# A change to a kernel

A Trainium2 kernel in raw Bass. Each change is traced through the code before it is run; then its result is given, and at the end why.

## The inputs

From the reference program:

~~~python
D_MODEL = 1024
BATCH = 1
SEQ = 512
DEPTH = 2
GRID_W = 64
CTX_LEN = 256
N_EVEN = (DEPTH + 1) // 2
N_ODD = DEPTH // 2
N_MOD = 6
ATT_WIDTH = D_MODEL // 2
HY_WIDTH = D_MODEL - ATT_WIDTH
ATT_V_DIM = 128
ATT_HEADS = ATT_WIDTH // ATT_V_DIM
ATT_QK_DIM = ATT_V_DIM // 2
Q_COLS = ATT_HEADS * 2 * ATT_QK_DIM
K_COLS = ATT_HEADS * 2 * ATT_QK_DIM
V_COLS = ATT_HEADS * ATT_V_DIM
KV_START = Q_COLS
HY_START = Q_COLS + K_COLS + V_COLS
HY_COLS = 3 * HY_WIDTH
IN_COLS = HY_START + HY_COLS
Q_BLOCK = 128
ROPE_BASE = 10000.0
HY_POS_EMB = 33
HY_FILTER_HIDDEN = 64
HY_SHORT_CONV = 3
HY_DECAY_TARGET = 1e-2
HY_FAST_DECAY_PCT = 0.3
HY_SLOW_DECAY_PCT = 1.5
HY_FILTER_STD = 0.005
POOL_WINDOWS = (2, 4, 8, 16)
POOL_GROUPS = len(POOL_WINDOWS)
POOL_GROUP_DIM = D_MODEL // POOL_GROUPS
D_FF = 4 * D_MODEL
NORM_EPS = 1e-6
SUBLN_EPS = 1e-5
LRU_WIDTH = D_MODEL
LRU_BLOCKS = 8
LRU_BLOCK_W = LRU_WIDTH // LRU_BLOCKS
CONV_W = 4
LRU_C = 8.0
MLA_HEADS = 8
QK_NOPE = 128
QK_ROPE = 64
def setup_inputs(seed=0):
    out = dict(first_inputs(seed))
    for name, value in second_inputs(seed + 1).items():
        if name != "x":
            out[name + "_2"] = value
    return out
def setup_inputs(seed=0):
    import zlib
    import numpy as np
    out = dict(_drawn_inputs(seed))
    spreads = {}
    factors = {'norm1_g': 3.292,
     'mix_b_out': 6.543,
     'lam_q1': 7.462,
     'lam_k1': 3.005,
     'lam_q2': 8.0,
     'lam_k2': 6.724,
     'subln_g': 5.003,
     'hy_conv_b': 8.0,
     'hy_pos_b1': 8.0,
     'hy_freq1': 8.0,
     'hy_pos_b2': 7.807,
     'hy_freq2': 8.0,
     'pool_scale': 4.847,
     'conv_b_2': 4.994,
     'lru_ba_2': 47.095,
     'lru_bx_2': 21.934,
     'q_norm_g_2': 8.0,
     'kv_norm_g_2': 8.0,
     'final_norm_g_2': 26.456}
    for name, (base, spread) in spreads.items():
        noise = np.random.default_rng([zlib.crc32(name.encode()), seed]).standard_normal(out[name].shape)
        drawn = base * np.exp(spread * noise) if base else spread * noise
        out[name] = jnp.asarray(drawn.astype(out[name].dtype))
    for name, factor in factors.items():
        out[name] = (out[name] * factor).astype(out[name].dtype)
    return out
~~~

## The kernel

This version passes the check below. Parts that the changes do not touch are left out, as marked.

~~~python
import math
import numpy as np
import concourse.bass as bass
from concourse import mybir
D, T, C = 1024, 512, 256
P = 128
KD = D // P
FF = 4 * D
F2 = -(-8 * D // (3 * 256)) * 256
SLOT = 2048
RING = 3
ADA_COLS = 384
ADA_N = 6 * D // ADA_COLS
ADA_DEEP = 4
CTX_ADA_N = -(-2 * D // ADA_COLS)
LATE_N = ADA_N - CTX_ADA_N
HALF1 = FF // P // 2
HALF2 = F2 // P // 2
HEADS1, HEADS2 = 4, 8
KEYS1 = T + C
POOL = (2, 4, 8, 16)
PAD = max(POOL) // 2
LAM_INIT = 0.8 - 0.6 * math.exp(-0.3 * 0)
ROUND = 1.5 * 2.0 ** 23
TWO_PI_HI = 6.28125
TWO_PI_MID = float(np.float32(round((2 * math.pi - TWO_PI_HI) * 2 ** 20) / 2 ** 20))
TWO_PI_LO = 2 * math.pi - TWO_PI_HI - TWO_PI_MID
SIN_MAX = 3.1415925
_WIDTHS = [("ada_b0", 48), ("ada_b1", 48), ("ada_b2", 48), ("ada_b3", 48),
           ("norm1_g0", 8), ("norm1_g1", 8), ("norm2_g0", 8), ("norm2_g1", 8),
           ("mix_b_in", 24), ("mix_b_out", 8), ("subln_g", 1), ("lam", 4),
           ("conv_w0", 12), ("conv_w1", 12), ("conv_w2", 12), ("conv_b", 12), ("hy_bias", 4),
           ("pos_b1", 1), ("freq1", 1), ("pos_b2", 1), ("freq2", 1),
           ("pool_scale", 8), ("final_g", 8), ("c", 8), ("c_ctx", 8), ("c_2", 8),
# ... lines 35 to 41 stand in the diff
    VEC[_name] = (_at, _n)
    _at += _n
VEC_N = _at
_MLP1 = [("up", FF // P // 4, 8, 2), ("down", 8, HALF1, 1)] * 2
_FFN2 = [("gateup", HALF2, 8, 2), ("down", 8, HALF2, 1)] * 2
_STAGES = [("q", 2, 8, 2), ("k", 2, 8, 2), ("v", 2, 8, 2), ("hy", 6, 8, 2), ("out", 4, 8, 2)]
_STAGES += _MLP1 + _MLP1
for _l in range(2):
    _STAGES += [("xlru", 4, 8, 2), ("gate_b", 4, 8, 2), ("qkv", 2, 8, 2), ("gate_a", 4, 8, 2),
                ("out2", 4, 8, 2)] + _FFN2
class Stage:
    def __init__(self, index, name, slots, kt, mt):
        self.index, self.name, self.slots, self.kt, self.mt = index, name, slots, kt, mt
        self.outs = {"k": 4, "v": 6, "gateup": 1, "down": 0, "out2": 0}.get(name, mt)
        self.staged = name not in ("gate_b", "qkv", "gate_a", "gateup", "down", "out2")
        self.takes = {"gateup": 1, "down": 1, "out2": 2}.get(name, 0)
# ... lines 58 to 60 left out
def make_stages():
# ... lines 62 to 70 left out
    halves = [(0, CTX_ADA_N + n, n, half) for n in range(LATE_N) for half in range(2)]
    for (i, s), count in zip(((0, 0), (0, 1), (1, 0), (1, 1), (2, 0), (2, 1)) + tuple((3, s) for s in range(5)),
                             (1, 1, 1, 1, 4, 4, 2, 2, 2, 1, 1)):
# ... lines 74 to 86 left out
        for (st, s), (after, t) in zip(section, section[1:]):
# ... lines 88 to 99 left out
        self.sem = ctx.enter_context(nc.semaphore(name))
        self.step, self.raised, self.seen = step, 0, {}
    def next(self, me, n=1):
        self.seen[me.name] = self.seen.get(me.name, 0) + n
        return self.seen[me.name] * self.step
# ... lines 105 to 107 left out
        self.done = Signal(nc, ctx, f"{name}_done")
    def count(self, ins, sig):
        sig.raised += 1
        self.last = (sig, sig.raised)
        return ins
    def own(self):
        sig, n = self.last
        return sig.sem, n * sig.step
def build(nc, a, out):
    from contextlib import ExitStack
    f32, f32r, i32 = mybir.dt.float32, mybir.dt.float32r, mybir.dt.int32
# ... lines 119 to 121 left out
    with ctx:
        base0 = (nc.sbuf_base + 31) // 32 * 32
        total = (nc.sbuf_bytes_remaining - 64) // 4
        ctx.enter_context(nc.sbuf_tensor("slab", [P, total], f32))
        cursor = [base0]
        def place(name, shape, dt=f32, at=None):
            size = 4 * int(np.prod(shape[1:]))
            where = cursor[0] if at is None else at
            if at is None:
                cursor[0] += (size + 31) // 32 * 32
                assert cursor[0] <= base0 + 4 * total, (name, cursor[0])
            return nc.alloc_sbuf_tensor_at(name, list(shape), dt, offset=where)
        h = place("residual", [P, KD, T])
        first_at = cursor[0]
        first_home = place("first_rows", [P, CTX_ADA_N, ADA_COLS])
        xh = place("x_hi", [P, KD, T], f32r, at=first_at)
# ... lines 138 to 140 left out
        xl = place("x_lo", [P, KD, T], f32r, at=xz_at)
        raw_at = cursor[0]
        raw = place("w_raw", [P, RING, SLOT])
        wl = place("w_lo", [P, RING, SLOT], f32r, at=raw_at)
# ... lines 145 to 150 left out
        ada_w = place("ada_w", [P, 2, 4 * ADA_COLS])
        extra = place("extra", [P, 6, T], at=ada_at)
        staging = place("staging", [P, 2, T])
        rstd = place("rstd", [P, T])
        sq = place("squares", [P, 2, T])
        t1 = place("t1", [P, T])
        ones = place("ones", [P, P])
        ident = place("ident", [P, P])
        causal = place("causal", [P, P])
        acc = place("ada_acc", [P, ADA_COLS])
        vec = place("vec", [P, VEC_N])
        mods = place("mods", [P, 2, 48])
        modc = place("mods_ctx", [P, 3 * CTX_ADA_N])
        sc = place("sig_c", [P, 16])
        sc2 = place("silu_c", [P, 8, 2])
        gain = place("gain", [P, 8])
        gainc = place("gain_ctx", [P, 8])
        decay4 = place("lru_decay", [P, 16])
        cols = place("cols", [P, 32])
        sp = place("softplus", [P, 3, 16])
        shift_acc = place("shift_acc", [P, 2 * P])
        shift_out = place("shift_out", [P, 2])
        warm = place("warm", [P, 1])
        eps12 = place("eps12", [P, 1])
        eps_ones = place("eps_ones", [P, P])
        hid_h = place("hidden_hi", [P, 16, T], f32r, at=big_at)
        hid_l = place("hidden_lo", [P, 16, T], f32r, at=big_at + 4 * 16 * T)
        ch = place("ctx_hi", [P, KD, C], f32r, at=small_at)
        cz = place("ctx_mod", [P, KD, C], at=small_at + 4 * KD * C)
        cl = place("ctx_lo", [P, KD, C], f32r, at=small_at + 4 * KD * C)
        lamp, eps6, eps5, lame, neglam, postg = (cols[:, 0:2], cols[:, 2:3], cols[:, 3:4], cols[:, 4:6],
                                                 cols[:, 6:7], cols[:, 7:8])
        fb = cols[:, 8:10]
        sums, rsum = cols[:, 16:20], cols[:, 20:24]
        negmax = cols[:, 12:16]
        rowmax = cols[:, 24:28]
        ps = ctx.enter_context(nc.psum_tensor("psum", [P, 8, T], f32))
        def B(i, n=T):
            return ps[:, i, 0:n]
        def V(name, j=0, n=1, p=P):
            return vec[0:p, VEC[name][0] + j:VEC[name][0] + j + n]
        signals = {}
        def S(name, step=1):
            if name not in signals:
                signals[name] = Signal(nc, ctx, name, step)
            return signals[name]
        def L(name):
            return S(name, 16)
        w_loaded = [L("w_loaded%d" % r) for r in range(RING)]
        w_hi_ready, w_split = S("w_hi_ready"), S("w_split")
        slots = [(st, s) for st in stages for s in range(st.slots)]
        taken, hid_hi_ready = S("taken"), S("hid_hi_ready")
        def acc_of(n):
            return sq[:, 0, 0:ADA_COLS] if n < LATE_N and n % 2 else acc[:, :]
        def ada_place(n):
            return (0, CTX_ADA_N + n) if n < LATE_N else ((n - LATE_N) // ADA_N + 1, (n - LATE_N) % ADA_N)
        slot_done = S("slot_done")
        evacuated = S("evacuated")
# ... lines 209 to 215 stand in the diff
        ada_read, ada_stored = S("ada_read"), S("ada_stored")
        mixed, mlp1, mlp2 = stages[0:5], stages[5:9], stages[9:13]
        apart = (0, 1)
        hybrid = [stages[13:22], stages[22:31]]
        sites = [Site(n, *x) for n, x in enumerate((
            (mlp1[0], (0, 24), True), (mlp2[0], (1, 24), False),
            (hybrid[0][0], (0, 0), False), (hybrid[0][5], (0, 24), True),
            (hybrid[1][0], (1, 0), False), (hybrid[1][5], (1, 24), True)))]
        site_of = {x.g0: x for x in sites}
        merged = sites[2]
        x_used, scaled = S("x_used"), S("scaled")
        part_squared, part_hi = S("part_squared"), S("part_hi")
        sum_added = S("sum_added")
        alone_h, alone_l = hid_h[:, 8:16, :], hid_l[:, 8:16, :]
        def unscaled(site):
# ... lines 231 to 255 left out
        def _(eng):
            me = engines["sync"]
            me.e = eng
            def load(dst, src, sig):
                me.count(eng.dma_start(dst, src).then_inc(L(sig).sem, 16), L(sig))
            def load_first_ada(n):
                b = n % ADA_DEEP
                if n >= ADA_DEEP:
                    eng.wait_ge(ada_cols.sem, n - ADA_DEEP + 1)
                for half in range(2):
                    eng.dma_start(first_w[:, b, half, :], a["ada0"][2 * n + half]).then_inc(first_loaded[b].sem, 16)
            def load_ada(layer, c, n, half):
                if n:
                    eng.wait_ge(ada_read.sem, 2 * n + half - 1)
                eng.dma_start(ada_w[:, half, :], a["ada%d" % layer][2 * c + half]).then_inc(ada_loaded[half].sem, 16)
            def load_slot(st, s):
                g = st.slot0 + s
                if g >= RING:
                    eng.wait_ge(slot_done.sem, g - RING + 1)
                eng.dma_start(raw[:, g % RING, 0:st.floats], a["w%d" % st.index][s]).then_inc(w_loaded[g % RING].sem, 16)
                if g >= 2:
                    before, b = slots[g - 2]
                    for layer, c, n, half in before.ada.get(b, []):
                        load_ada(layer, c, n, half)
            def load_stage(st, first=0):
# ... lines 281 to 287 stand in the diff
                load(h[:, k4, :], a["xT"].rearrange("(k p) t -> p k t", p=P)[:, k4, :], "x_loaded%d" % half)
            load(big[:, 0:4, :].rearrange("p a (b t) -> p (a b) t", t=C),
                 a["ctxT"].rearrange("(k p) t -> p k t", p=P), "ctx_loaded")
            for n in range(1, ADA_DEEP):
                load_first_ada(n)
            load_slot(mixed[0], 0)
            for n in range(ADA_DEEP, CTX_ADA_N):
                load_first_ada(n)
            load_slot(mixed[0], 1)
# ... lines 297 to 302 stand in the diff
                load_stage(st)
            load_slot(mixed[4], 0)
            load_slot(mixed[4], 1)
            eng.wait_ge(S("head1").sem, HEADS1)
            load(big[:, 0:4, :], a["dft_cos"].rearrange("(k p) t -> p k t", p=P), "dft_loaded")
            load(big[:, 4:8, :], a["dft_sin"].rearrange("(k p) t -> p k t", p=P), "dft_loaded")
            load(small[0:33, 6, 0:64], a["pos_w1"], "filter_loaded")
            load(extra[0:33, 0, :], a["pos_z"], "filter_loaded")
            load(small[0:64, 6, 64:128], a["pos_w2"], "filter_loaded")
            load(small[0:64, 4:6, :], a["pos_w3"].rearrange("p (a n) -> p a n", a=2), "filter_loaded")
            load(small[:, 0:4, :], a["decay"].rearrange("(k p) t -> p k t", p=P), "filter_loaded")
            eng.wait_ge(S("taps").sem, 4)
            load(small[:, 4:8, :], a["dft_sin_back"].rearrange("(k p) t -> p k t", p=P), "dft_back_loaded")
            load_stage(mixed[4], 2)
            load_slot(mlp1[0], 0)
            load_slot(mlp1[0], 1)
            load_slot(mlp1[0], 2)
            load_slot(mlp1[0], 3)
            load(small[:, 4, :].bitcast(i32), a["pos2"], "pos2_loaded")
# ... lines 322 to 326 left out
            load(big[:, 8:12, :], a["pool_inv"].rearrange("g p t -> p g t"), "pool_loaded")
            load(big[:, 12:16, :], a["pool_w"].rearrange("p (a n) -> p a n", a=4), "pool_loaded")
            for st in mlp2:
                load_stage(st, 2 if st is mlp2[0] else 0)
            for l in range(2):
# ... lines 332 to 334 left out
                load(small[:, 0:4, :], a["lru_w"][l].rearrange("p (a n) -> p a n", a=4), "lru_loaded")
# ... lines 336 to 339 left out
                for pair in range(HEADS2 // 2):
                    if pair:
                        eng.wait_ge(S("proj_out").sem, 9 * (4 * l + pair))
                    load(w_q, a["w_uq"][l, pair].rearrange("k p n -> p k n"), "proj_loaded")
                    load(w_k, a["w_ukv"][l, pair, :, 0:256], "proj_loaded")
                    load(w_v, a["w_ukv"][l, pair, :, 256:512], "proj_loaded")
# ... lines 346 to 350 left out
            for k in range(KD):
                eng.wait_ge(S("out_ready").sem, k + 1)
                load(out[k * P:(k + 1) * P, :], h[:, k, :], "stored")
            eng.wait_ge(L("stored").sem, 16 * (KD))
        @block.tensor
        def _(eng):
            me = engines["tensor"]
            me.e = eng
            mm = nc.tensor.matmul
# ... lines 360 to 367 left out
            def three(o, w_h, w_l, x_h, x_l, first, last):
                mm(o, w_h, x_h, start=first, stop=False)
                mm(o, w_h, x_l, start=False, stop=False)
                return mm(o, w_l, x_h, start=False, stop=last)
            def slot(st, s, x_h, x_l, wait_k=None, x_read=None):
# ... lines 373 to 377 left out
                if st.name == "v":
                    for o in range(KEYS1 // P):
                        dst = ps[:, 2 * r + (0, 1, 4)[o // 2], (o % 2) * 256:(o % 2) * 256 + 256]
# ... lines 381 to 395 left out
                        if x_read and k < st.kt - 1:
                            ins.then_inc(x_read.sem, 1)
                ins.then_inc(slot_done.sem, 1)
            def next_k(k):
                eng.wait_ge(x_ready.sem, x_ready.next(me))
            def ada_columns(steps):
                if steps:
                    eng.wait_ge(acc_ready.sem, steps[-1] + 1)
                for n in steps:
                    ada_column(n)
            def ada_column(n):
                for j in range(3):
                    at = 3 * (n % 2) + j
                    ins = mm(ps[:, 7, at:at + 1], acc_of(n)[:, j * P:(j + 1) * P], ones[:, 0:1],
                             start=True, stop=True)
                ins.then_inc(ada_cols.sem, 1)
# ... lines 412 to 426 stand in the diff
                if site is merged:
                    mm(B(6), ones[:], t1[:], start=True, stop=False)
                    mm(B(6), eps_ones[:], first_sum, start=False, stop=True)
                    ins = mm(B(5), ones[:], first_sum, start=True, stop=True)
                else:
                    ins = mm(B(6), ones[:], t1[:], start=True, stop=True)
                me.count(ins.then_inc(S("ssq_ready").sem, 1), S("ssq_ready"))
            def shift_columns(site):
                eng.wait_ge(S("shift_summed").sem, site.index + 1)
                for o in range(2):
                    ins = mm(ps[:, 4, o:o + 1], shift_acc[:, o * P:(o + 1) * P], ones[:, 0:1], start=True, stop=True)
                ins.then_inc(S("shift_cols").sem, 1)
            def products(st, x_h, x_l, first_waits=True):
                site = site_of.get(st.slot0)
                for s in range(st.slots):
                    if site and s == 0:
                        def next_part(k):
                            if k == 3:
                                row_sums(site)
                            next_k(k)
                        shift_columns(site)
                        slot(st, s, *unscaled(site), next_part, x_used)
                    else:
                        slot(st, s, x_h, x_l, next_k if s == bool(site) and first_waits else None)
                    ada_columns(st.cols.get(s, ()))
            def mlp(section):
                for n, st in enumerate(section):
                    if st.kt == KD:
                        products(st, xh, xl, first_waits=n == 0)
                    else:
                        products(st, hid_h, hid_l)
            def first_sum_of(n):
                eng.wait_ge(S("sq_summed").sem, S("sq_summed").next(me))
                me.count(mm(B(6, n), ones[:], t1[:, 0:n], start=True, stop=True).then_inc(S("ssq_ready").sem, 1), S("ssq_ready"))
# ... lines 461 to 467 stand in the diff
            turn(0)
            first_ada(2)
            turn(1)
            first_sum_of(C)
            for n in range(3, CTX_ADA_N):
                first_ada(n)
                turn(n - 1)
            me.count(turn(CTX_ADA_N - 1).then_inc(S("ada_turned").sem, 1), S("ada_turned"))
            products(mixed[0], xh, xl)
            products(mixed[1], xh, xl)
            products(mixed[2], xh, xl, False)
            products(mixed[3], xh, xl, False)
            def scores1(n):
                hd, q = steps1[n]
                for c in range(2):
                    eng.wait_ge(S("exp1").sem, max(0, 2 * (n - 1) + c + 1))
                    r = slice(64 * c, 64 * c + 64)
                    mm(ps[:, 2 * c, :], big[r, hd, q * P:(q + 1) * P], KT1[r, hd, 0:T], start=True, stop=True)
# ... lines 486 to 491 stand in the diff
                for j in range(KEYS1 // P):
                    ins = mm(B(6), big[:, 10 + j, hd * P:(hd + 1) * P], small[:, j, :], start=j == 0, stop=j == 5)
                me.count(ins.then_inc(S("values1").sem, 1), S("values1"))
            def osum1():
                eng.wait_ge(S("osq1").sem, S("osq1").next(me))
                me.count(mm(B(7), ones[:], sq[:, 0, :], start=True, stop=True).then_inc(S("osum1").sem, 1), S("osum1"))
            scores1(0)
            for n, (hd, q) in enumerate(steps1):
                if n + 1 < len(steps1):
                    scores1(n + 1)
                if hd and q == 0:
                    values1(hd - 1)
                if hd and q == 1:
                    osum1()
                eng.wait_ge(S("weights1").sem, S("weights1").next(me))
                eng.wait_ge(S("turned1").sem, max(0, n))
                for j in range(KEYS1 // P):
                    ins = nc.tensor.transpose(ps[:, 4 + j // 4, (j % 4) * P:(j % 4 + 1) * P],
                                              rows1(n)[:, j * P:(j + 1) * P], ident[:])
# ... lines 511 to 513 left out
            eng.wait_ge(L("filter_loaded").sem, L("filter_loaded").next(me, 5))
            eng.wait_ge(S("head1").sem, HEADS1)
            me.count(mm(ps[0:64, 0, :], small[0:33, 6, 0:64], extra[0:33, 0, :], start=True, stop=True).then_inc(S("pos_out").sem, 1), S("pos_out"))
            eng.wait_ge(S("sines").sem, S("sines").next(me))
            me.count(mm(ps[0:64, 1, :], small[0:64, 6, 64:128], extra[0:64, 1, :], start=True, stop=True).then_inc(S("pos_out").sem, 1), S("pos_out"))
            eng.wait_ge(S("sines").sem, S("sines").next(me))
            for t in range(4):
                eng.wait_ge(S("taps_used").sem, max(0, t - 1))
                for half in range(2):
                    ins = mm(B(2 + 2 * (t % 2) + half), extra[0:64, 2, t * P:(t + 1) * P], small[0:64, 4 + half, :],
                             start=True, stop=True)
                me.count(ins.then_inc(S("taps").sem, 1), S("taps"))
            for j in range(4):
                eng.wait_ge(S("u_turned").sem, max(0, j - 1))
                for t in range(4):
                    ins = nc.tensor.transpose(ps[:, 6 + j % 2, t * P:(t + 1) * P], big[:, 20 + j, t * P:(t + 1) * P], ident[:])
                me.count(ins.then_inc(S("u_turns").sem, 1), S("u_turns"))
            eng.wait_ge(L("dft_loaded").sem, L("dft_loaded").next(me, 2))
            eng.wait_ge(S("taps_used").sem, 4)
            eng.wait_ge(S("u_turned").sem, 4)
            for t in range(4):
                ins = mm(ps[0:1, 6, :], big[:, 4 + t, 0:1], big[:, 8 + t, :], start=t == 0, stop=t == 3)
            me.count(ins.then_inc(S("nyquist").sem, 1), S("nyquist"))
            for n in range(16):
                which, part, f = n // 8, n // 4 % 2, n % 4
                eng.wait_ge(S("spectrum_out").sem, max(0, n - 3))
                for t in range(4):
                    src = small[:, t, :] if which else big[:, 8 + 4 * part + t, :]
                    ins = mm(B(n % 4), big[:, 4 * part + t, f * P:(f + 1) * P], src, start=t == 0, stop=t == 3)
                me.count(ins.then_inc(S("spectrum").sem, 1), S("spectrum"))
            eng.wait_ge(L("dft_back_loaded").sem, L("dft_back_loaded").next(me))
            for f in range(4):
                eng.wait_ge(S("product_ready").sem, S("product_ready").next(me))
                for j in range(4):
                    mm(B(4 + j), big[:, 8 + f, j * P:(j + 1) * P], big[:, f, :], start=f == 0, stop=False)
                    ins = mm(B(4 + j), big[:, 12 + f, j * P:(j + 1) * P], small[:, 4 + f, :], start=False, stop=f == 3)
# ... lines 550 to 554 left out
            eng.wait_ge(L("pool_loaded").sem, L("pool_loaded").next(me, 2))
            for n in range(KD):
# ... lines 557 to 559 left out
                for k in range(2):
                    at = (2 * g + k) * 256 + m * P
                    ins = mm(B(5 + n % 2), big[:, 12 + at // T, at % T:at % T + P], big[:, 2 * g + k, :],
# ... lines 563 to 565 left out
            for l in range(2):
                products(hybrid[l][0], xh, xl)
                eng.wait_ge(L("lru_loaded").sem, L("lru_loaded").next(me))
                gates = [(st, s) for st in hybrid[l][1:4] for s in range(st.slots)]
                for n, (st, s) in enumerate(gates):
                    if n < KD:
# ... lines 572 to 575 left out
                        mm(B(bank), LRU_W[:, t, :], big[:, t, :], start=True, stop=True)
                        mm(B(bank + 1), LRU_W[:, 8 + t, :], big[:, t, :], start=True, stop=True).then_inc(S("gates_out").sem, 1)
                    if n == KD:
                        eng.wait_ge(S("latents_squared").sem, l + 1)
                        for k in range(2):
                            mm(B(4), ones[:], sq[:, k, :], start=k == 0, stop=k == 1)
                        mm(B(5), ones[:], latent2, start=True, stop=True).then_inc(S("latents_summed").sem, 1)
# ... lines 583 to 585 left out
                def proj2(pair, o):
                    if o == 0:
                        eng.wait_ge(L("proj_loaded").sem, L("proj_loaded").next(me, 3))
# ... lines 589 to 591 left out
                    if o < 3:
                        for k in range(2):
                            ins = mm(B(count % 2), w_q[:, k, o * P:(o + 1) * P], big[:, 24 + k, :],
                                     start=k == 0, stop=k == 1)
                    elif o < 5:
                        ins = mm(B(count % 2), w_k[:, (o - 3) * P:(o - 2) * P], big[:, 26, :], start=True, stop=True)
                    else:
                        t = o - 5
                        ins = mm(B(count % 2, 256), big[:, 26, t * P:(t + 1) * P], w_v, start=True, stop=True)
                    me.count(ins.then_inc(S("proj_out").sem, 1), S("proj_out"))
                def scores2(i):
# ... lines 603 to 610 left out
                    mm(dst, qk[hd][:, q * P:keys], qk[3 + hd][:, 0:keys], start=True, stop=False)
                    mm(dst, qk[2][rows, q * P:keys], big[rows, 27, 0:keys], start=False, stop=True).then_inc(S("scores2").sem, 1)
                def values2(hd):
# ... lines 614 to 618 left out
                    for j in range(4):
                        ins = mm(ps[:, 7, j * P:T], v2[:, j, hd % 2 * P:(hd % 2 + 1) * P], extra[:, j, j * P:T],
# ... lines 621 to 627 left out
                for i in range(steps2):
# ... lines 629 to 639 left out
                    for j in range(q + 1):
                        ins = nc.tensor.transpose(ps[:, 5 + n % 2, j * P:(j + 1) * P],
                                                  exp_rows[n % 3][:, j * P:(j + 1) * P], ident[:])
# ... lines 643 to 648 left out
        def _(eng):
# ... lines 650 to 652 left out
            def norm_root(tiles, n, width, eps, loaded):
                added = S("sq_added").seen.get("scalar", 0)
                eng.wait_ge(S("ssq_ready").sem, S("ssq_ready").seen.get("scalar", 0))
                for k, x in enumerate(tiles):
                    if k in loaded:
                        eng.wait_ge(L(loaded[k]).sem, 16)
# ... lines 659 to 737 left out
            def angle_sine(st, s):
                if st is mlp1[1] and s in (2, 4):
                    eng.wait_ge(S("angles2").sem, S("angles2").next(me))
                    at = small[:, 5 if s == 2 else 6, :]
                    me.count(act(at, at, ACT.Sin).then_inc(S("sines2").sem, 1), S("sines2"))
# ... lines 743 to 775 left out
            eng.wait_ge(L("vec_loaded").sem, L("vec_loaded").next(me))
# ... lines 777 to 784 left out
            me.count(act(lame, ps[:, 6, 0:2], ACT.Exp).then_inc(S("lam_exp").sem, 1), S("lam_exp"))
# ... lines 786 to 798 left out
            stage(mixed[2], lambda s, o, r, dst: act(
                dst[:, 0:256], ps[:, 2 * r + (0, 1, 4)[o // 2], (o % 2) * 256:(o % 2) * 256 + 256], ACT.Copy))
            stage(mixed[3], lambda s, o, r, dst: act(dst, B(2 * r + o), ident_f, bias=V("mix_b_in", 12 + 2 * s + o)))
            def exps1(n):
                for c in range(2):
# ... lines 804 to 810 left out
                    me.count(act(dst, ps[:, 2 * c:2 * c + 2, :].rearrange("p a t -> p (a t)")[:, 0:KEYS1],
# ... lines 812 to 824 left out
            for n, (hd, q) in enumerate(steps1):
# ... lines 826 to 830 left out
                me.count(act(small[:, 0:6, q * P:(q + 1) * P],
                                        ps[:, 4:6, :].rearrange("p a t -> p (a t)")[:, 0:KEYS1].rearrange("p (j t) -> p j t", t=P),
# ... lines 833 to 851 left out
            me.count(act(sq[0:1, 0, :], ps[0:1, 6, :], ACT.Copy, scale=V("dft_scale", p=1)).then_inc(S("nyquist_read").sem, 1), S("nyquist_read"))
            eng.wait_ge(*me.own())
            for n in range(16):
# ... lines 855 to 859 left out
                elif f == 0:
                    ins = act(dst, B(n % 4), ACT.Copy, scale=V("dft_scale"))
# ... lines 862 to 968 left out
        def _(eng):
            me = engines["vector"]
            me.e = eng
            v = nc.vector
            def inverse_root(n=T):
                eng.wait_ge(S("root_ready").sem, S("root_ready").next(me))
                me.count(v.reciprocal(rstd[:, 0:n], rstd[:, 0:n]).then_inc(me.done.sem, 1), me.done)
                eng.wait_ge(*me.own())
            def summed(tiles, n):
                for k in range(tiles):
                    eng.wait_ge(S("sq_ready").sem, S("sq_ready").next(me))
                    if k:
                        sig = S("sq_added")
                        me.count(v.tensor_tensor(t1[:, 0:n], t1[:, 0:n], sq[:, k % 2, 0:n], ALU.add).then_inc(sig.sem, 1), sig)
                        eng.wait_ge(*me.own())
# ... lines 984 to 990 stand in the diff
                    me.count(v.tensor_tensor(o, x, rstd[:, 0:n], ALU.mult).then_inc(me.done.sem, 1), me.done)
                eng.wait_ge(*me.own())
                root_free()
            def modulated(tiles, g, shift, x_h, x_l):
                def low(k):
                    eng.wait_ge(S("hi_ready").sem, S("hi_ready").next(me))
                    me.count(v.tensor_tensor(x_l[k], tiles[k], x_h[k].bitcast(f32), ALU.subtract).then_inc(x_ready.sem, 1), x_ready)
                    eng.wait_ge(*me.own())
                for k, x in enumerate(tiles):
                    me.count(v.tensor_scalar(x, x, g[:, k:k + 1], shift[:, k:k + 1], ALU.mult, ALU.add).then_inc(S("y_ready").sem, 1), S("y_ready"))
                    eng.wait_ge(*me.own())
                    if k >= 1:
                        low(k - 1)
                low(len(tiles) - 1)
            def split_norm(tiles, n, g, shift, x_h, x_l):
# ... lines 1006 to 1047 left out
            def scale_tiles(site):
# ... lines 1049 to 1051 left out
                me.count(v.tensor_copy(shift_out[:], ps[:, 4, 0:2]).then_inc(me.done.sem, 1), me.done)
# ... lines 1053 to 1116 left out
            def ada_products(layer, n, half):
                c = sc2[:, :, 0] if layer < 2 else V("c_2", 0, 8)
                eng.wait_ge(ada_loaded[half].sem, 16 * (n + 1))
                for k in range(4):
                    w = ada_w[:, half, k * ADA_COLS:(k + 1) * ADA_COLS]
                    kk, to = 4 * half + k, acc_of(n)
                    if kk == 0:
                        ins = v.tensor_scalar(to, w, c[:, 0:1], None, ALU.mult)
                    else:
                        ins = v.scalar_tensor_tensor(to, w, c[:, kk:kk + 1], to, ALU.mult, ALU.add)
# ... lines 1127 to 1134 left out
            def ada_store(layer, c, n):
                at = 3 * (n % 2)
                me.count(v.tensor_tensor(mods[:, layer % 2, 3 * c:3 * c + 3], ps[:, 7, at:at + 3], V("ada_b%d" % layer, 3 * c, 3),
                                         ALU.add).then_inc(ada_stored.sem, 1), ada_stored)
            def modulation(st, s):
                if s in st.cols:
                    eng.wait_ge(ada_cols.sem, CTX_ADA_N + st.cols[s][-1] + 1)
# ... lines 1142 to 1145 left out
            def rotary2(st, s):
                if st is mlp1[1] and s == 1:
                    eng.wait_ge(L("pos2_loaded").sem, L("pos2_loaded").next(me))
# ... lines 1149 to 1219 left out
                    eng.wait_ge(slot_done.sem, g + 1)
                    for o in range(2):
                        m = 2 * s + o
                        me.count(v.scalar_tensor_tensor(h[:, m, :], B(2 * r + o), mods[:, l, 16 + m:17 + m], h[:, m, :],
                                                        ALU.mult, ALU.add).then_inc(taken.sem, 1), taken)
                        eng.wait_ge(*me.own())
                    for o in range(2):
                        part_sum(2 * s + o, site)
            def gains(dst, scale, g=None):
                if g is None:
                    me.count(v.tensor_scalar(dst, scale, 1.0, None, ALU.add).then_inc(me.done.sem, 1), me.done)
                    eng.wait_ge(*me.own())
                else:
                    me.count(v.scalar_tensor_tensor(dst, scale, 1.0, g, ALU.add, ALU.mult).then_inc(me.done.sem, 1), me.done)
                    eng.wait_ge(*me.own())
            h_tiles = [h[:, k, :] for k in range(KD)]
# ... lines 1236 to 1241 stand in the diff
            eng.wait_ge(*me.own())
            me.count(v.memset(eps5, 1e-5).then_inc(me.done.sem, 1), me.done)
            eng.wait_ge(*me.own())
            me.count(v.memset(eps12[:], 1e-12).then_inc(me.done.sem, 1), me.done)
            eng.wait_ge(*me.own())
            me.count(v.memset(eps_ones[:], 1e-6).then_inc(me.done.sem, 1), me.done)
            eng.wait_ge(*me.own())
            eng.wait_ge(L("vec_loaded").sem, L("vec_loaded").next(me))
            me.count(v.tensor_tensor(lamp[0:64, :], V("lam", 0, 4, 64).rearrange("p (a b) -> p a b", b=2)[:, :, 0],
                                                     V("lam", 0, 4, 64).rearrange("p (a b) -> p a b", b=2)[:, :, 1], ALU.mult).then_inc(S("consts_ready").sem, 1), S("consts_ready"))
            eng.wait_ge(*me.own())
            ap = V("ap0", 0, 16)
            me.count(v.tensor_scalar(sp[:, 2, :], ap, -1.0, None, ALU.mult).then_inc(me.done.sem, 1), me.done)
            eng.wait_ge(*me.own())
            me.count(v.tensor_tensor(sp[:, 1, :], sp[:, 2, :], ap, ALU.max).then_inc(S("sp_abs").sem, 1), S("sp_abs"))
            eng.wait_ge(*me.own())
            eng.wait_ge(S("sig_c").sem, S("sig_c").next(me))
            me.count(v.tensor_tensor(sc2[:, :, 0], sc[:, 0:8], V("c", 0, 8), ALU.mult).then_inc(me.done.sem, 1), me.done)
            eng.wait_ge(*me.own())
            me.count(v.tensor_tensor(sc2[:, :, 1], sc[:, 8:16], V("c_ctx", 0, 8), ALU.mult).then_inc(S("silu_ready").sem, 1), S("silu_ready"))
# ... lines 1262 to 1310 left out
            turned = ps[:, 7, 8:8 + 6 * CTX_ADA_N].rearrange("p (m b) -> p m b", b=2)
            me.count(v.tensor_tensor(mods[:, 0, 0:3 * CTX_ADA_N], turned[:, :, 0], V("ada_b0", 0, 3 * CTX_ADA_N), ALU.add).then_inc(me.done.sem, 1), me.done)
# ... lines 1313 to 1316 left out
            me.count(v.tensor_tensor(modc[:], turned[:, :, 1], V("ada_b0", 0, 3 * CTX_ADA_N), ALU.add).then_inc(me.done.sem, 1), me.done)
# ... lines 1318 to 1320 left out
            eng.wait_ge(L("rope1_loaded").sem, L("rope1_loaded").next(me))
            eng.wait_ge(L("vbias_loaded").sem, L("vbias_loaded").next(me))
# ... lines 1323 to 1358 left out
            def max1(n):
                for c in range(2):
                    at = 2 * (n % 2) + c
                    eng.wait_ge(S("scores1").sem, S("scores1").next(me))
                    me.count(v.reduce_max(rowmax[:, at:at + 1], ps[:, 2 * c:2 * c + 2, :].rearrange("p a t -> p (a t)")[:, 0:KEYS1], AX).then_inc(me.done.sem, 1), me.done)
                    eng.wait_ge(*me.own())
                    me.count(v.tensor_scalar(negmax[:, at:at + 1], rowmax[:, at:at + 1], -(64 ** -0.5), None, ALU.mult).then_inc(S("negmax1").sem, 1), S("negmax1"))
                    eng.wait_ge(*me.own())
            def combine1(n):
                at = 2 * (n % 2)
                eng.wait_ge(S("exp1").sem, S("exp1").next(me, 2))
                me.count(v.reciprocal(rsum[:, at:at + 2], sums[:, at:at + 2]).then_inc(me.done.sem, 1), me.done)
                eng.wait_ge(*me.own())
                me.count(v.tensor_tensor(rsum[:, at + 1:at + 2], rsum[:, at + 1:at + 2], neglam, ALU.mult).then_inc(me.done.sem, 1), me.done)
                eng.wait_ge(*me.own())
                me.count(v.tensor_scalar(rows1(n), rows1(n), rsum[:, at:at + 1], None, ALU.mult).then_inc(me.done.sem, 1), me.done)
                eng.wait_ge(*me.own())
                me.count(v.scalar_tensor_tensor(rows1(n), other1, rsum[:, at + 1:at + 2], rows1(n),
# ... lines 1377 to 1396 left out
            for n in range(2):
                eng.wait_ge(S("pos_out").sem, S("pos_out").next(me))
                me.count(v.tensor_scalar(extra[0:64, 4, :], ps[0:64, n, :], V("freq%d" % (n + 1), p=64), fb[0:64, n:n + 1],
# ... lines 1400 to 1403 left out
            eng.wait_ge(L("filter_loaded").sem, L("filter_loaded").next(me, 5))
# ... lines 1405 to 1462 left out
            eng.wait_ge(L("pool_loaded").sem, L("pool_loaded").next(me, 2))
# ... lines 1464 to 1505 left out
            for l in range(2):
# ... lines 1507 to 1572 left out
                eng.wait_ge(L("causal_loaded").sem, 16 * (1))
# ... lines 1574 to 1579 left out
                def max2(n):
                    q, c = n % 4, n % 3
                    eng.wait_ge(S("scores2").sem, n + 1)
                    diagonal = ps[:, 2 + c, q * P:(q + 1) * P]
# ... lines 1584 to 1639 left out
def columns(x):
    x = np.asarray(x, np.float32).reshape(-1)
    full = np.zeros(-(-x.size // P) * P, np.float32)
    full[:x.size] = x
    return full.reshape(-1, P).T
def layouts(i):
    f = {}
    v = {"mix_b_in": i["mix_b_in"][0], "mix_b_out": i["mix_b_out"][0], "subln_g": i["subln_g"][0],
         "conv_b": i["hy_conv_b"][0], "hy_bias": i["hy_bias"][0], "pos_b1": i["hy_pos_b1"][0],
         "freq1": i["hy_freq1"][0], "pos_b2": i["hy_pos_b2"][0], "freq2": i["hy_freq2"][0],
         "pool_scale": i["pool_scale"][0], "final_g": i["final_g"], "c": i["c"][0], "c_ctx": i["c_ctx"],
         "c_2": i["c_2"][0], "final_norm_g": i["final_norm_g_2"]}
    for n in range(2):
        v.update({"ada_b%d" % n: i["ada_b"][n], "ada_b%d" % (n + 2): i["b_ada_2"][n],
                  "norm1_g%d" % n: i["norm1_g"][n], "norm2_g%d" % n: i["norm2_g"][n],
                  "cw%d" % n: i["conv_w_2"][n].reshape(-1), "cb%d" % n: i["conv_b_2"][n],
                  "ba%d" % n: i["lru_ba_2"][n].reshape(-1), "bx%d" % n: i["lru_bx_2"][n].reshape(-1),
                  "ap%d" % n: i["lru_a_param_2"][n], "qg%d" % n: i["q_norm_g_2"][n], "kg%d" % n: i["kv_norm_g_2"][n]})
    for n in range(3):
        v["conv_w%d" % n] = i["hy_conv_w"][0, n]
    packed = {k: columns(x) for k, x in v.items()}
    packed["lam"] = np.concatenate([columns(i[k][0]) for k in ("lam_q1", "lam_k1", "lam_q2", "lam_k2")], 1)
    p = np.arange(P)
    freq = (p % 64) // 32 * 16 + p % 16
# ... lines 1664 to 1669 stand in the diff
    f["ctxT"] = np.ascontiguousarray(i["ctx"][0].T)
    f["ident"] = np.eye(P, dtype=np.float32)
    f["causal"] = np.where(p[None, :] <= p[:, None], 0.0, -1e30).astype(np.float32)
    for n in range(4):
        w = (i["ada_w"] if n < 2 else i["w_ada_2"])[n % 2]
        w = w.reshape(2, 4, P, ADA_N, ADA_COLS).transpose(3, 0, 2, 1, 4)
        f["ada%d" % n] = np.ascontiguousarray(w.reshape(2 * ADA_N, P, 4 * ADA_COLS))
    ws = []
    m = i["mix_w_in"][0]
    ws += [m[:, 0:512], m[:, 512:1024], m[:, 1024:1536], m[:, 1536:3072], i["mix_w_out"][0]]
    for n in range(2):
        w1, w2 = i["mlp_w1"][n], i["mlp_w2"][n]
        for half in range(2):
            r = slice(half * FF // 2, (half + 1) * FF // 2)
            ws += [w1[:, r], w2[r]]
    order = np.concatenate([np.arange(0, 16), np.arange(32, 48), np.arange(16, 32), np.arange(48, 64)])
# ... lines 1686 to 1697 left out
    t = np.arange(T)
    inv = (np.float32(10000.0) ** (-np.arange(16, dtype=np.float32) / np.float32(16))).astype(np.float32)
    pos = np.where(((p // 32) % 2 == 0)[:, None], (t // 64)[None, :], (t % 64)[None, :]).astype(np.float32)
    ang = (pos * inv[p % 16][:, None]).astype(np.float32).astype(np.float64)
    sign = np.where(p % 32 < 16, -1.0, 1.0)[:, None]
    f["rope1"] = np.stack([np.cos(ang), sign * np.sin(ang)]).astype(np.float32)
    f["v_bias"] = np.ascontiguousarray(np.broadcast_to(i["mix_b_in"][0, 1024:1536], (P, 512)))
    w = 2 * np.pi * np.outer(t, t) / (2 * T)
    f["dft_cos"] = np.cos(w).astype(np.float32)
    s = np.sin(w)
    s[:, 0] = (-1.0) ** t
    f["dft_sin"] = s.astype(np.float32)
    f["dft_sin_back"] = np.ascontiguousarray(f["dft_sin"].T)
    f["pos_w1"], f["pos_w2"], f["pos_w3"] = (np.ascontiguousarray(i[k][0]) for k in ("hy_pos_w1", "hy_pos_w2", "hy_pos_w3"))
    lin = np.linspace(0.0, 1.0, T, dtype=np.float32)
    bands = np.linspace(1e-4, 15, 16, dtype=np.float32)
    ang = (np.float32(2 * math.pi / T) * t.astype(np.float32))[:, None] * bands[None, :]
    f["pos_z"] = np.ascontiguousarray(np.concatenate([lin[:, None], np.cos(ang), -np.sin(ang)], 1).T.astype(np.float32))
    low, high = math.log(1e-2) / 1.5, math.log(1e-2) / 0.3
    deltas = np.linspace(low, high, 512, dtype=np.float32)
    f["decay"] = np.exp(-lin[:, None] * np.abs(deltas)[None, :]).astype(np.float32)
    inv_n = np.stack([1.0 / (np.clip(t + n - n // 2, 0, T) - np.clip(t - n // 2, 0, T)) for n in POOL]).astype(np.float32)
# ... lines 1720 to 1727 left out
        .reshape(2, P, 384) for q in range(4)]) for n in range(2)]))
# ... lines 1729 to 1732 left out
def kernel(**inputs):
# ... lines 1734 to 1740 left out
    out = nc.dram_tensor("out_xT", (D, T), _mybir.dt.float32, kind="ExternalOutput").ap()
# ... lines 1742 to 1744 left out
~~~

## The check

Each version is built for the chip and then run in the instruction-level simulator with its race detector on. The run must end, and the outputs must be finite and agree with the reference within bounds. A version can fail by a data race, a semaphore race, a deadlock, NaN or inf, wrong values, a read of memory that it has not written, or a refusal by the build. The simulator fills memory that was never written with NaN and refuses most reads of bytes that still belong to an earlier tile.

## Change 1, to the kernel above

~~~diff
--- before.py
+++ after.py
@@ -35,7 +35,7 @@
            ("cw0", 32), ("cw1", 32), ("cb0", 8), ("cb1", 8), ("ba0", 8), ("ba1", 8),
            ("bx0", 8), ("bx1", 8), ("ap0", 8), ("ap1", 8), ("qg0", 2), ("qg1", 2),
            ("kg0", 1), ("kg1", 1), ("final_norm_g", 8), ("inv_freq", 1), ("rope_sign", 1),
-           ("dft_scale", 1)]
+           ("dft_scale", 1), ("group_sum", 2)]
 VEC = {}
 _at = 0
 for _name, _n in _WIDTHS:
@@ -209,7 +209,7 @@
         staging_used = S("staging_used")
         x_ready = S("x_ready")
         ada_loaded = [L("ada_loaded0"), L("ada_loaded1")]
-        first_rows = first_home[0:2, :, :]
+        first_rows = first_home[:, :, :]
         first_loaded = [L("first_loaded%d" % b) for b in range(ADA_DEEP)]
         first_w = big[:, 4:28, :].rearrange("p a t -> p (a t)").rearrange("p (b h n) -> p b h n", b=ADA_DEEP, h=2)
         ada_used, acc_ready, ada_cols = S("ada_used"), S("acc_ready"), S("ada_cols")
@@ -281,7 +281,6 @@
                 for s in range(first, st.slots):
                     load_slot(st, s)
             load(vec[:], a["vec"], "vec_loaded")
-            load(ident[:], a["ident"], "ident_loaded")
             load_first_ada(0)
             for half in range(2):
                 k4 = slice(4 * half, 4 * half + 4)
@@ -297,6 +296,7 @@
             load(big[:, 28:30, :], a["rope1"].rearrange("b p t -> p b t"), "rope1_loaded")
             load(big[:, 30, :], a["v_bias"], "vbias_loaded")
             load_slot(mixed[1], 0)
+            load(ident[:], a["ident"], "ident_loaded")
             load(causal[:], a["causal"], "causal_loaded")
             load_stage(mixed[1], 1)
             for st in mixed[2:4]:
@@ -412,15 +412,15 @@
             def first_ada(n):
                 eng.wait_ge(first_loaded[n % ADA_DEEP].sem, 32 * (n // ADA_DEEP + 1))
                 for kk in range(KD):
-                    at = kk % 4 * ADA_COLS
-                    ins = mm(ps[0:2, n, 0:ADA_COLS], sc2[:, kk, :], first_w[:, n % ADA_DEEP, kk // 4, at:at + ADA_COLS],
-                             start=kk == 0, stop=kk == KD - 1)
+                    q, at = 32 * (kk % 4), kk % 4 * ADA_COLS
+                    ins = mm(ps[q:q + 2, n, 0:ADA_COLS], sc2[:, kk, :], first_w[:, n % ADA_DEEP, kk // 4, at:at + ADA_COLS],
+                             start=kk < 4, stop=kk >= 4, tile_position=(0, q))
                 ins.then_inc(ada_cols.sem, 1)
             def turn(n):
                 eng.wait_ge(ada_used.sem, n + 1)
                 for t in range(3):
-                    ins = mm(ps[:, 7, 8 + 6 * n + 2 * t:10 + 6 * n + 2 * t], first_rows[0:2, n, t * P:(t + 1) * P],
-                             ident[0:2, 0:2], start=True, stop=True)
+                    ins = mm(ps[:, 7, 8 + 6 * n + 2 * t:10 + 6 * n + 2 * t], first_rows[:, n, t * P:(t + 1) * P],
+                             V("group_sum", 0, 2), start=True, stop=True)
                 return ins
             def row_sums(site=None):
                 eng.wait_ge(sum_added.sem, sum_added.next(me, 2 * (KD - 1) if site is merged else KD - 1))
@@ -461,7 +461,6 @@
             eng.wait_ge(S("consts_ready").sem, S("consts_ready").next(me))
             me.count(mm(ps[:, 6, 0:2], ones[0:64, :], lamp[0:64, :], start=True, stop=True).then_inc(S("lam_sums").sem, 1), S("lam_sums"))
             eng.wait_ge(S("silu_ready").sem, S("silu_ready").next(me))
-            eng.wait_ge(L("ident_loaded").sem, L("ident_loaded").next(me))
             first_ada(0)
             first_ada(1)
             first_sum_of(T)
@@ -486,6 +485,7 @@
                     me.count(mm(ps[:, 2 * c + 1, 0:C], big[r, hd, q * P:(q + 1) * P],
                                            KT1[r, hd, T:KEYS1], start=True, stop=True).then_inc(S("scores1").sem, 1), S("scores1"))
             eng.wait_ge(S("proj1_ready").sem, S("proj1_ready").next(me))
+            eng.wait_ge(L("ident_loaded").sem, L("ident_loaded").next(me))
             def values1(hd):
                 eng.wait_ge(S("turned1").sem, 4 * hd + 4)
                 eng.wait_ge(S("head1").sem, hd)
@@ -984,7 +984,7 @@
                 me.count(v.tensor_copy(cols[:, 10:11], cols[:, 30:31]).then_inc(S("sq_summed").sem, 1), S("sq_summed"))
             def row_copy(n):
                 eng.wait_ge(ada_cols.sem, n + 1)
-                v.tensor_copy(first_rows[:, n, :], ps[0:2, n, 0:ADA_COLS]).then_inc(ada_used.sem, 1)
+                v.tensor_copy(first_rows[:, n, :], ps[:, n, 0:ADA_COLS]).then_inc(ada_used.sem, 1)
             def normed(tiles, n, outs):
                 inverse_root(n)
                 for x, o in zip(tiles, outs):
@@ -1236,6 +1236,8 @@
             x_hi, x_lo = [xh[:, k, :] for k in range(KD)], [xl[:, k, :] for k in range(KD)]
             me.count(v.memset(ones[:], 1.0).then_inc(me.done.sem, 1), me.done)
             eng.wait_ge(*me.own())
+            me.count(v.memset(ps[:, 0:CTX_ADA_N, 0:ADA_COLS], 0.0).then_inc(me.done.sem, 1), me.done)
+            eng.wait_ge(*me.own())
             me.count(v.memset(eps6, 1e-6).then_inc(me.done.sem, 1), me.done)
             eng.wait_ge(*me.own())
             me.count(v.memset(cols[:, 30:31], 0.0).then_inc(me.done.sem, 1), me.done)
@@ -1664,6 +1666,7 @@
     packed["inv_freq"] = (np.float32(10000.0) ** (-(2 * freq).astype(np.float32) / np.float32(64))).astype(np.float32)[:, None]
     packed["rope_sign"] = np.where(p % 32 < 16, -1.0, 1.0).astype(np.float32)[:, None]
     packed["dft_scale"] = np.where(p == 0, 0.5 / T, 1.0 / T).astype(np.float32)[:, None]
+    packed["group_sum"] = (p[:, None] % 32 == np.arange(2)[None, :]).astype(np.float32)
     f["vec"] = np.ascontiguousarray(np.concatenate([packed[k] for k, _ in _WIDTHS], 1))
     assert f["vec"].shape == (P, VEC_N)
     f["xT"] = np.ascontiguousarray(i["x"][0].T)
~~~

### Trace

1. The diff in order.
- `_WIDTHS` gains `("group_sum", 2)` as the last entry, so `VEC_N` and the tile `vec` grow by 2 columns.
- `first_rows` becomes all 128 partitions of `first_home` instead of partitions 0 and 1.
- The `ident` load moves behind `load_slot(mixed[1], 0)`.
- `first_ada` writes `ps[q:q+2, n, 0:384]` at q = 0, 32, 64, 96, with `tile_position=(0, q)` and new start and stop flags.
- `turn` contracts over 128 partitions against `V("group_sum", 0, 2)`.
- The tensor queue's `ident_loaded` wait moves to just after `proj1_ready`.
- `row_copy` copies 128 partitions of bank n.
- The vector queue gains a memset of `ps[:, 0:CTX_ADA_N, 0:ADA_COLS]`.
- `layouts` packs `group_sum`.

2. Widths. `group_sum` comes last, so no earlier `VEC` offset moves. `packed["group_sum"]` compares (128,1) with (1,2), giving (128,2), equal to the declared width. The concatenation follows `_WIDTHS`, and the assert on `(P, VEC_N)` holds. Growth is 8 bytes per partition, or at most one 32-byte step.

3. Arithmetic of `first_ada`. CTX_ADA_N = ceil(2048/384) = 6, so n runs 0 to 5 in banks 0 to 5.
- kk=0 goes to partitions 0:2 with start, kk=1 to 32:34, kk=2 to 64:66 and kk=3 to 96:98, each with start.
- kk=4 returns to 0:2 with start False and stop True, and kk=7 ends at 96:98.
Each quadrant therefore sums two products, kk and kk+4. The weight index `kk // 4` and offset `kk % 4 * 384` are unchanged, so all eight k tiles are covered once.

4. Does the start of kk=1 erase the open group of kk=0 in the same bank? The Trainium skill's PSUM page states that the start flag clears bits over one bank times the quadrants written, and that groups in different quadrants are independent. M=2 at q rounds to partitions q to q+31, one quadrant. kk=4 finds its own bits set and adds.

5. Is the operand form legal? The stationary operand `sc2[:, kk, :]` is 128 by 2, starting at partition 0, so row tile 0 agrees with `tile_position`. The output starts at q, a multiple of 32 and at most 96, with 2 rows inside a 32-column tile. N=384 floats fits a bank. `sc2` is f32, and `big` feeds the same matmul as before. The TensorE page requires the column position to match the output's start partition, and it does. Collisions between row tiles do not arise, because every matmul uses all 128 rows; distinct column tiles may share a bank on disjoint partitions.

6. What do partitions 2 to 31, 34 to 63 and the rest hold when `row_copy` reads them? No matmul writes their data. The new memset covers banks 0 to 5, columns 0:384, all partitions, which is exactly the range copied for n = 0 to 5. The write is fp32 from the vector engine, legal for PSUM. A matmul may set bits on those rows without touching their data, so they stay 0.0. Unwritten NaN is therefore not met.

7. Is the memset ordered before the matmuls? It is followed by `eng.wait_ge(*me.own())`, so it has completed before the later vector instructions issue, among them the one that raises `consts_ready`. The tensor queue's first matmul waits for `consts_ready`, and `first_ada(0)` also for `silu_ready`. Both precede any PE write to banks 0 to 5. Printed early uses of other banks are `ps[:, 6, 0:2]`, B(6) and, in `turn`, bank 7. The scalar queue's opening lines are partly left out; its printed early read is of bank 6.

8. Does the extra `me.done` increment shift a count? `count` records `sig.raised`, and `own` uses the recorded value, so the vector's own waits follow. No printed wait on another queue uses a fixed number of `vector_done`.

9. `row_copy(n)` waits `ada_cols >= n + 1`. The increment rides on the kk=7 matmul. The TensorE page says matmuls start and end in program order, also across tiles, so kk=4 to 6 are complete too. While bank n is read, PE may work in bank n+1, 6 or 7: distinct banks.

10. `turn(n)` waits `ada_used >= n + 1`, then reads `first_rows[:, n, t*128:...]` as a 128 by 128 stationary operand, and moving [128,2]. Output column b at row m is the sum over p with p % 32 == b, so b=0 gathers partitions 0, 32, 64, 96 and b=1 gathers 1, 33, 65, 97. That is the full sum for `c` and for `c_ctx`, in the layout that `turned` reads with b=2. Partitions with p % 32 >= 2 have weight 0 and finite value 0. The last output column is 8 + 30 + 4 + 1 = 43, in bank 7.

11. Who orders PE's read of `group_sum` in `vec`? PE has no direct `vec_loaded` wait here. The vector queue waits `vec_loaded` before raising `consts_ready`, and PE waits on that. The chain closes it before the first turn.

12. The wider `first_rows` shares bytes with `x_hi`. Could `x_hi` be written at partitions 2 and up while a turn still reads? The `x_hi` writes span all partitions, so they already overlapped rows 0 and 1. They derive from tiles modulated with the `mods` that come from `turned`, so they follow `ada_turned`, raised on the last matmul of `turn(5)`. The exact wait sits in lines left out. Placement lines 138 to 140 are also hidden, but `first_home` was already allocated as [P, 6, 384], so its bytes do not grow.

13. The `ident` move. `turn` no longer reads it. The next printed uses are the transposes in the `steps1` loop, after the new wait for 16, and all later transposes follow on the same queue. The load has no wait of its own; `load_slot(mixed[1], 0)` is g = 2, below RING = 3, so it does not wait on `slot_done`. Any attached ada load already stood before `causal` and the following slots. PE needs `ident` only after `proj1_ready`, so no cycle forms.

14. Reuse of banks 0 to 5 from `products(mixed[0])` on: PE has by then waited `ada_used >= 6`, so every wide copy has completed.

15. Weighing. The riskiest new access is `row_copy` over 128 partitions of a bank where only eight rows receive products; the ordered memset closes it. The remaining risk is the builder's treatment of `tile_position` and the hidden lines around the `x_hi` overlay. No printed line gives a fault, so the forecast is a pass.

Verdict before the run: it passes the check (chance of passing: 83 in 100).

### Result

The version passed the check. It also gave the right result on a Trainium2 chip.

## Why change 1 passed

A near version read memory that it had not written, or went out of bounds:

~~~text
RuntimeError: Attempt to read data for psum tensor psum (id: 1) accessed memory that's partially uninitialized
~~~

From that version to this one (the hunks that bear on the fault; 8 others are left out):

~~~diff
--- before.py
+++ after.py
@@ -1238,4 +1237,6 @@
             me.count(v.memset(ones[:], 1.0).then_inc(me.done.sem, 1), me.done)
             eng.wait_ge(*me.own())
+            me.count(v.memset(ps[:, 0:CTX_ADA_N, 0:ADA_COLS], 0.0).then_inc(me.done.sem, 1), me.done)
+            eng.wait_ge(*me.own())
             me.count(v.memset(eps6, 1e-6).then_inc(me.done.sem, 1), me.done)
             eng.wait_ge(*me.own())
~~~

The place most easily broken is `row_copy`: `ps[:, n, 0:ADA_COLS]` now reads all 128 partitions of bank n, while `ps[q:q + 2, n, 0:ADA_COLS]` writes only eight rows (q = 0, 32, 64, 96). The other 120 must hold defined data. `v.memset(ps[:, 0:CTX_ADA_N, 0:ADA_COLS], 0.0)` writes exactly the range copied, banks 0 to 5. Its own wait, followed by `consts_ready`, on which PE waits, orders it before the matmuls.

The near version lacked this memset, and its message says that a read of psum tensor `psum` was "partially uninitialized". The message names no instruction; the read is likely `row_copy(0)`, the first wide copy. Eight other hunks differ and are not printed; the heading of the diff counts them as not bearing on the fault.

The deciding rule, that a read may not touch PSUM never written, comes from the check and the message. The sums also hold: the PSUM page keeps `has_written` per quadrant and column, so each group's start flag leaves the other three groups' bits alone. `group_sum` then adds rows with equal p % 32 and gives the zeroed rows weight 0. On a chip without the memset, those rows would hold whatever earlier kernels left there (0.0 in a fresh process), and a NaN among it would survive a zero weight; not run.

The trace in hindsight. Step 6 decided it: it set the 128-partition copy against the eight rows written and closed the gap with the memset, whose range it matched to n = 0 to 5. Steps 7 and 9 supplied the ordering on both sides. Recounted: six banks, eight product rows, last `turn` column 8 + 30 + 4 + 1 = 43, and slot g = 2 below RING = 3. Step 12 rested on left-out lines for the order of `x_hi` writes after the turns, and step 7 on partly hidden scalar lines. The pass and the correct chip result settle the doubt about `tile_position`; for the `x_hi` overlay they show no fault in these runs.

To carry over. When a copy out of PSUM is widened from the rows that matmuls write to all partitions, check that every other row and column in the copied range has an earlier, ordered write, even if a later product weights those rows by zero.
